# A change to a kernel

A Trainium2 kernel in raw Bass. Each change is traced through the code before it is run; then its result is given, and at the end why.

## The inputs

From the reference program:

~~~python
D_MODEL = 1024
BATCH = 1
SEQ = 512
DEPTH = 2
EPS = 1e-6
ROPE_THETA = 500000.0
Q_BLOCK = 128
D_FF = 2816
NEG_BIG = -1e30
FORCE_SCORE = 1e9
A_HEADS = 6
A_Q_RANK = 192
A_KV_RANK = 128
A_NOPE = 64
A_ROPE = 32
A_V = 64
B_HEADS = 6
B_KV_GROUPS = 2
B_HPG = B_HEADS // B_KV_GROUPS
B_DH = 64
B_ROT = B_DH // 4
CMP_LEN = 32
CMP_STRIDE = 16
SLC_LEN = 64
SLC_TOPN = 16
WINDOW = 512
C_HEADS = 4
C_DH = 32
C_ROT = C_DH // 4
MIX_WIDTH = A_HEADS * A_V + B_HEADS * B_DH + C_HEADS * 2 * C_DH
A_COLS = A_Q_RANK + A_KV_RANK + A_ROPE
B_COLS = B_HEADS * B_DH + 6 * B_KV_GROUPS * B_DH + 3 * B_HEADS
C_COLS = 3 * C_HEADS * 2 * C_DH
IN_COLS = A_COLS + B_COLS + C_COLS
DEPTH_2 = 1
D_MIX = D_MODEL
ATTN_HEAD_DIM = 64
ATTN_HEADS = (D_MIX // 2) // ATTN_HEAD_DIM
ATTN_WIDTH = ATTN_HEADS * ATTN_HEAD_DIM
DILATED_PATTERNS = ((128, 1), (512, 4), (2048, 16))
ALIBI_MAX_BIAS = 8.0
HGRN_KEY_DIM = 128
HGRN_VAL_DIM = 128
HGRN_HEADS = (D_MIX - ATTN_WIDTH) // HGRN_VAL_DIM
def setup_inputs(seed=0):
    out = dict(first_inputs(seed))
    for name, value in second_inputs(seed + 1).items():
        if name != "x":
            out[name + "_2"] = value
    return out
def setup_inputs(seed=0):
    import zlib
    import numpy as np
    out = dict(_drawn_inputs(seed))
    spreads = {}
    factors = {'ffn1_norm': 3.199,
     'mla_q_norm': 8.0,
     'mla_kv_norm': 5.676,
     'nsa_pe_k': 7.491,
     'diff_lk2': 2.71,
     'diff_sub_norm': 3.958,
     'ffn2_norm': 3.801,
     'norm1_w_2': 3.356,
     'attn_q_norm_w_2': 7.552,
     'attn_k_norm_w_2': 8.0,
     'hgrn_lb_fwd_2': 7.317,
     'hgrn_lb_bwd_2': 8.0,
     'hgrn_out_norm_w_2': 5.171,
     'norm2_w_2': 4.223}
    for name, (base, spread) in spreads.items():
        noise = np.random.default_rng([zlib.crc32(name.encode()), seed]).standard_normal(out[name].shape)
        drawn = base * np.exp(spread * noise) if base else spread * noise
        out[name] = jnp.asarray(drawn.astype(out[name].dtype))
    for name, factor in factors.items():
        out[name] = (out[name] * factor).astype(out[name].dtype)
    return out
~~~

## The kernel

This version passes the check below. Parts that the changes do not touch are left out, as marked.

~~~python
import math
import numpy as np
import concourse.bass as bass
from concourse import mybir
F32 = mybir.dt.float32
F32R = mybir.dt.float32r
BF16 = mybir.dt.bfloat16
I32 = mybir.dt.int32
ALU = mybir.AluOpType
ACT = mybir.ActivationFunctionType
AX = mybir.AxisListType
P = 128
D = 1024
T = 512
LAYERS = 2
KC = D // P
NT = T // P
D_FF = 2816
FFN_ITEMS = D_FF // P
# ... lines 20 to 22 left out
A_HEADS, A_QR, A_NOPE, A_ROPE = 6, 192, 64, 32
A_DK = A_NOPE + A_ROPE
B_GROUPS, B_HPG, B_DH = 2, 3, 64
B_HEADS = B_GROUPS * B_HPG
B_ROT = B_DH // 4
CMP_LEN, CMP_STRIDE = 32, 16
# ... lines 29 to 42 left out
SLOTS = 4
ITEM = 3 * D
WCOLS = ITEM // KC
MOE_SLOTS = 8
MIX_ITEMS = 12
# ... lines 48 to 50 left out
SECOND_OUT = FEATURE_ITEMS + TOKEN_ITEMS
# ... lines 52 to 55 left out
COL_FFN1, COL_MIX, COL_FFN2 = 0, 16, 32
# ... lines 57 to 64 left out
SPREAD_AT = COL_DK + 1
ROW_LAM = 0
# ... lines 67 to 73 stand in the diff
C_IOTA = C_INV + 3
N_CONST = C_IOTA + CAP
# ... lines 76 to 78 left out
def constants():
    c = np.zeros((P, N_CONST), np.float32)
    c[:, C_ID:C_ID + P] = np.eye(P)
    for b in range(2):
# ... lines 83 to 93 stand in the diff
    c[:, C_ROWM] = p >= CMP_LEN - 1
    for n, (period, first, rot) in enumerate(((P, 64, A_ROPE), (64, 0, B_ROT), (32, 0, C_ROT))):
        inv = (1.0 / (np.float32(THETA) ** (np.arange(0, rot, 2, dtype=np.float32) / np.float32(rot)))).astype(np.float32)
        for b in range(0, P, period):
# ... lines 98 to 101 left out
    mult = np.zeros(dist.shape)
# ... lines 103 to 113 left out
        self.at, self.own, self.reg, self.rate, self.mark = {}, {}, None, {}, {}
# ... lines 115 to 119 left out
    def next(self, sem, n=1, lag=0):
        self.at[sem.name] = self.at.get(sem.name, 0) + n
        return self.value(sem, self.at[sem.name] - lag)
    def skip(self, sem, n=1):
        self.at[sem.name] = self.at.get(sem.name, 0) + n
# ... lines 125 to 127 left out
    def made(self, sem, lag=0):
# ... lines 129 to 139 left out
def program(nc, ffn_w, mix_w, second_w, moe_w, x_in, pos_in, cols_in, rows_in, const_in, const2_in, out):
# ... lines 141 to 151 left out
    ring = sb("ring", SLOTS * ITEM).rearrange("p (s n) -> p s n", s=SLOTS)
    mix = sb("mix", 18432)
    const = sb("const", N_CONST)
# ... lines 155 to 160 left out
    sq = sb("sq", 2 * T).rearrange("p (b n) -> p b n", b=2)
# ... lines 162 to 168 left out
    bank = [banks[:, b] for b in range(8)]
    def new(*names):
        made = [nc.alloc_semaphore(n) for n in names]
        return made if len(names) > 1 else made[0]
    consts_in, second_in, stored = new("consts_in", "second_in", "stored")
    gains_in, ones_ready, tables_ready = new("gains_in", "ones_ready", "tables_ready")
    chunk_in = [new(f"chunk_in{k}") for k in range(KC)]
    w_in = [new(f"w_in{s}") for s in range(SLOTS)]
    up_in = [new(f"up_in{j}") for j in range(MOE_SLOTS // 2)]
    down_in = [new(f"down_in{j}") for j in range(MOE_SLOTS // 2)]
    met = {e: new(f"met_{e}") for e in ("pe", "act", "dve", "pool")}
    step_dve, step_act, for_act, for_dve = new("step_dve", "step_act", "for_act", "for_dve")
    x_high, x_low, x_squared, x_summed = new("x_high", "x_low", "x_squared", "x_summed")
    sums_ready, mean_ready, root_ready = new("sums_ready", "mean_ready", "root_ready")
    gate_ready, gate_scaled = new("gate_ready", "gate_scaled")
    x2_squared, x2_summed, sums2_ready, x_final = new("x2_squared", "x2_summed", "sums2_ready", "x_final")
# ... lines 185 to 190 stand in the diff
    expert_up, expert_silu, expert_hid = new("expert_up", "expert_silu", "expert_hid")
    hid_turned, hid_copied, y_high = new("hid_turned", "hid_copied", "y_high")
    spread_turned, spread_copied = new("spread_turned", "spread_copied")
    piece_high, piece_split = new("piece_high", "piece_split")
    prod_ready, taken_act, taken_dve = new("prod_ready", "taken_act", "taken_dve")
    rot_ready, cos_done, rope_done = new("rot_ready", "cos_done", "rope_done")
# ... lines 197 to 220 left out
    cst = lambda at, n=1, r=slice(0, P): const[r, at:at + n]
# ... lines 222 to 225 left out
    QA, KA = chunks(0, 6), chunks(3072, 6)
    VA = view(6144, NT * 384, a=NT)
    CQ, CKV = chunks(7680, 2), chunks(8704, 1)
    QB, KB = chunks(9216, 3), view(10752, 4 * 544, a=4)
# ... lines 230 to 232 left out
    QC, KCc = chunks(14248, 2), chunks(15272, 2)
    VC = view(16296, NT * 256, a=NT)
    MORE, QUERY_RMS = view(17320, T), view(17832, T)
    KEYS, WIDE = slice(0, T), slice(T, T + CMP_LEN)
    THIRDS_HI = rounded("thirds_hi", "prob", 0, 6 * T).rearrange("p (b n) -> p b n", b=3)
    LAM, CB = small[:, 0:4], small[:, 4:8]
    MIXED_HI, MIXED_LO = h_lo, h_hi
    SILU, GU = chunks(0, 2), chunks(1024, 2)
    parts = rounded("ffn_parts", "mix", 2048, 14336)
    W_UP = parts[:, 0:8192].rearrange("p (b s n) -> p b s n", b=2, s=2)
    W_DOWN = parts[:, 8192:12288].rearrange("p (b s n) -> p b s n", b=2, s=2)
    SQUARES, SQ_SUM = [mix[:, 0:T], mix[:, 2 * T:3 * T], mix[:, 3 * T:4 * T]], mix[:, T:2 * T]
    FFN_X = [(h_hi, h_lo, parts[:, 12288:14336].rearrange("p (b s n) -> p b s n", b=2, s=2)),
             (rounded("x_parts_high", "prob", 0, KC * T).rearrange("p (k t) -> p k t", k=KC),
              rounded("x_parts_low", "mix", 14336, KC * T).rearrange("p (k t) -> p k t", k=KC),
              rounded("ffn_hidden", "h_lo", 0, 4 * T).rearrange("p (b s n) -> p b s n", b=2, s=2))]
    OUT_HI = [rounded(f"out_hi{n}", "mix", at, D).rearrange("p (k n) -> p k n", k=KC) for n, at in enumerate((7680, 10752, 11776))]
# ... lines 250 to 256 left out
    COS = [table[:, 1024 * n:1024 * n + 512] for n in range(3)]
    SIN = [table[:, 1024 * n + 512:1024 * n + 1024] for n in range(3)]
# ... lines 259 to 281 left out
    TOKENS_HI = [rounded("token_cols0", "mix", 16384, 4 * T), rounded("token_cols1", "prob", 0, 4 * T)]
# ... lines 283 to 324 left out
    def job(terms, p0, rows_, n, dst, scale=None, need=(), free=0, add=False, piece=None):
# ... lines 326 to 328 left out
    def mixer_jobs(b):
        r = []
        def feature(item, c0, m, dst, scale=None):
            at = sum(j["piece"] is not None for j in r)
            cut = lambda a: a[:, (b + item) % SLOTS].rearrange("p (k n) -> p k n", k=KC)[:, :, c0:c0 + m]
            hi = THIRDS_HI[:, (at + 1) % 3][:, 0:KC * m].rearrange("p (k n) -> p k n", k=KC)
            lo = cut(ring_lo)
            r.append(job([t for k in range(KC) for t in in_parts(hi[:, k], lo[:, k], h_hi[:, k], h_lo[:, k])], 0, m, T,
                         [(slice(0, m), dst)], scale, piece=dict(item=b + item, first=c0 == 0, raw=cut(ring), hi=hi, lo=lo)))
        feature(0, 0, 128, CQ[:, 0])
        feature(0, 128, 114, CQ[0:114, 1])
        feature(0, 242, 128, CKV[:, 0])
        for j in range(3):
            feature(1, P * j, P, KB[:, j, KEYS])
        for j in range(3):
            feature(2, P * j, P, QB[:, j], B_DH ** -0.5)
        w = ring[:, (b + MLA_ITEM) % SLOTS, :]
        uq = w[:, 0:1152].rearrange("p (k n) -> p k n", k=2)
        for m in range(A_HEADS):
            r.append(job([(uq[:, 0, 96 * m:96 * m + 96], CQ[:, 0]), (uq[0:96, 1, 96 * m:96 * m + 96], CQ[0:96, 1])],
                         0, 96, T, [(slice(0, 96), QA[0:96, m])], A_DK ** -0.5))
        for m in range(0, A_HEADS, 2):
            r.append(job([(w[:, 1152 + 64 * m:1280 + 64 * m], CKV[:, 0])], 0, P, T,
                         [(slice(64 * e, 64 * e + 64), KA[0:64, m + e]) for e in range(2)]))
        for i in range(NT):
            r.append(job([(CKV[:, 0, i * P:(i + 1) * P], w[:, 1536:1920])], 0, P, 384, [(slice(0, P), VA[:, i])]))
        feature(6, 0, P, KB[:, 3, KEYS])
        for j in range(2):
            feature(6, P + P * j, P, CQ[:, j])
        for j in range(2):
            feature(7, P * j, P, QC[:, j], C_DH ** -0.5)
        feature(7, 256, P, KCc[:, 0])
        feature(8, 0, P, KCc[:, 1])
        for j in range(2):
            feature(8, P + P * j, P, CQ[:, j])
        for n in (2, 5, 8, 21, 24, 27):
            r[n]["free"] = 1
        return r
    def mixed_out(b, his=OUT_HI, values=[(MIXED_HI[:, k, :], MIXED_LO[:, k, :]) for k in range(KC)]):
        r = []
        for q in range(KC):
            item, c0, width = b + q // 3, P * (q % 3), 384 if q < 6 else 256
            cut = lambda a: a[:, item % SLOTS, 0:KC * width].rearrange("p (k n) -> p k n", k=KC)[:, :, c0:c0 + P]
            hi, lo = his[q % len(his)], cut(ring_lo)
            r.append(job([t for k in range(KC) for t in in_parts(hi[:, k], lo[:, k], *values[k])], 0, P, T, x[:, q],
                         add=True, free=int(q in (2, 5, 7)), piece=dict(item=item, first=c0 == 0, raw=cut(ring), hi=hi, lo=lo)))
        return r
    def second_out(b):
        return mixed_out(b, WEIGHTS_HI, list(zip(SECOND_HI, SECOND_LO)))
    SECOND_FEATURES = [X[:, j] for X in (QD, KD, ZF, ZB, HQ) for j in range(4)]
    SECOND_TOKENS = [V[:, :, c:c + 256] for V in (GG, VI, VD) for c in (0, 256)]
    FEATURES = len(SECOND_FEATURES)
    def second_jobs(b):
        r = []
        for f, dst in enumerate(SECOND_FEATURES):
            item, c0, width = b + f // 3, P * (f % 3), 384 if f < 18 else 256
            cut = lambda a: a[:, item % SLOTS, 0:KC * width].rearrange("p (k n) -> p k n", k=KC)[:, :, c0:c0 + P]
            hi, lo = THIRDS_HI[:, f % 3][:, 0:D].rearrange("p (k n) -> p k n", k=KC), cut(ring_lo)
            r.append(job([t for k in range(KC) for t in in_parts(hi[:, k], lo[:, k], h_hi[:, k, :], h_lo[:, k, :])], 0, P, T, dst,
                         free=int(f % 3 == 2 or f == FEATURES - 1), piece=dict(item=item, first=c0 == 0, raw=cut(ring), hi=hi, lo=lo)))
        for n, dst in enumerate(SECOND_TOKENS):
            item = b + FEATURE_ITEMS + n
            cut = lambda a: a[:, item % SLOTS, 0:KC * 256].rearrange("p (k n) -> p k n", k=KC)
            hi, lo = TOKENS_HI[n % 2].rearrange("p (k n) -> p k n", k=KC), cut(ring_lo)
# ... lines 393 to 397 left out
    def two(sides, to, first=True, last=True, gate=(None, None), bias=None):
        return dict(tiles=[t for t, _ in sides], vs=[v for _, v in sides], to=to, first=first, last=last, gate=gate, bias=bias, at=0)
    def in_order(pairs):
        at = -1
        for u in pairs:
            at += u["first"]
            u["at"] = at
        return pairs
    def causal(q, k, v):
        return [dict(q=q[:, i * P:(i + 1) * P], k=k[:, 0:(i + 1) * P], n=(i + 1) * P, mask=(tri16, i * P),
                     blocks=i + 1, rows=P) for i in range(NT)], [v(j) for j in range(NT)]
    def mixer_pairs():
# ... lines 410 to 417 left out
        for j in range(B_HPG):
            gates = lambda w: [[GATE[:, i, 3 * (g * B_HPG + j) + w:3 * (g * B_HPG + j) + w + 1] for i in range(NT)] for g in range(B_GROUPS)]
            half = [slice(64 * g, 64 * g + 64) for g in range(B_GROUPS)]
            r.append(two([([dict(q=QB[s, j, i * P:(i + 1) * P], k=KCMP[s, :], n=N_CMP, mask=(cmp16(i), 0), blocks=1, rows=N_CMP)
                            for i in range(NT)], [VCMP[0:N_CMP, g, :]]) for g, s in enumerate(half)], 3 + j, True, False, gates(0)))
# ... lines 423 to 431 stand in the diff
            sides = []
            for m in (2 * n, 2 * n + 1):
                s = slice(64 * (m % 2), 64 * (m % 2) + 64)
                sides.append(([dict(q=QD[s, n, i * P:(i + 1) * P], k=KD[s, n], n=T, mask=None, blocks=NT, rows=P) for i in range(NT)],
# ... lines 436 to 444 left out
    def normed_pairs(pairs, a, lag):
        u = pairs_done(pairs, a, lag)
        return u if u is not None and u["to"] >= 6 else None
    HB = view(16384, 2 * 896, a=2)
# ... lines 449 to 469 stand in the diff
    projected = lambda n: n if n < 9 else n - len(LATENT_JOBS)
# ... lines 471 to 483 left out
    per_layer = 2 * FFN_ITEMS + MIX_ITEMS
# ... lines 485 to 495 left out
    for l in range(LAYERS):
        released += [release(down_split, 1) for n in range(FFN_ITEMS)]
        jobs = mixer_jobs(0)
# ... lines 499 to 508 left out
    def _(sp):
        def load(n, src):
            if n >= SLOTS:
                sp.wait_ge(*released[n - SLOTS])
            sp.dma_start(ring[:, n % SLOTS, :], src).then_inc(w_in[n % SLOTS], 16)
        def load_loop(n, src, trips):
            with sp.Fori(1, 1 + trips) as i:
                for r in range(SLOTS):
                    done, v = released[n + r]
                    each = released[n + r + 1][1] - v
                    sp.wait_ge(done, (i - 1) * (SLOTS * each) + v)
                    sp.dma_start(ring[:, (n + r) % SLOTS, :],
                                 src[bass.ds(i * SLOTS + r, 1)].rearrange("a p n -> (a p) n")).then_inc(w_in[(n + r) % SLOTS], 16)
        def load_ffn(n, src):
            for r in range(2 if n == 0 else 0, SLOTS):
                load(n + r, src[r])
            load_loop(n, src, FFN_TRIPS)
# ... lines 526 to 535 stand in the diff
        for l in range(LAYERS):
            b = l * per_layer
            load_ffn(b, ffn_w[2 * l])
            for r in range(MIX_ITEMS):
                load(b + FFN_ITEMS + r, mix_w[l, r])
            load_ffn(b + FFN_ITEMS + MIX_ITEMS, ffn_w[2 * l + 1])
        for r in range(SECOND_ITEMS):
            if r == SECOND_ITEMS - 1:
                sp.wait_ge(attended, LAYERS + 1)
            load(base_second + r, second_w[r])
        STEPS = MOE_SLOTS // 2
        def up_loads(j, src):
            if j < len(MOE_PAIR):
                sp.dma_start(MOE_PAIR[j][:, 0:4096], src[:, 0:4096]).then_inc(up_in[j], 16)
# ... lines 550 to 587 left out
    def _(pool):
        c = Count()
        pool.memset(ones, 1.0).then_inc(ones_ready, 1)
        pool.wait_ge(ones_ready, 1)
        def mixer_inputs(b):
            pieces_ = [j["piece"] for j in mixer_jobs(b) if j["piece"]]
            turns, done = turned_pairs(), c.at.get(rope_done.name, 0)
            def low(*list_):
                for n in list_:
                    q = pieces_[n]
                    pool.wait_ge(piece_high, c.next(piece_high))
                    pool.wait_ge(cos_done, c.made(cos_done))
# ... lines 600 to 606 stand in the diff
                    pool.tensor_tensor(X, X, cos, ALU.mult).then_inc(cos_done, c.one(cos_done))
            low(0, 1)
            low(2, 3, 4, 5, 6)
            if b == FFN_ITEMS:
# ... lines 611 to 614 left out
            pool.wait_ge(rope_done, done + 1)
            for m in range(A_HEADS):
                last = pool.tensor_copy(KA[64:96, m], CQ[64:96, 1])
# ... lines 618 to 638 stand in the diff
                if lows and a in LOWS_AT:
# ... lines 640 to 646 left out
        def out_low(q):
            pool.wait_ge(piece_high, c.next(piece_high))
            pool.tensor_tensor(q["lo"], q["raw"], q["hi"].bitcast(F32), ALU.subtract).then_inc(piece_split, 1)
        def up_low(base, n):
            w, s = ring[:, (base + n) % SLOTS, 0:2048], W_UP[:, n % 2]
            pool.wait_ge(w_high, c.next(w_high))
            pool.tensor_tensor(s[:, 1], w, s[:, 0].bitcast(F32), ALU.subtract).then_inc(up_split, 1)
        def down_low(base, n):
            w, s = ring[:, (base + n) % SLOTS, 2048:3072], W_DOWN[:, n % 2]
# ... lines 656 to 662 stand in the diff
            for j in mixed_out(b)[len(LOWS_AT):]:
                out_low(j["piece"])
            up_low(base, 0)
            up_low(base, 1)
            down_low(base, 0)
        def ffn(base):
            for n in range(SLOTS):
                up_low(base, n + 2)
                down_low(base, n + 1)
            with pool.Fori(0, FFN_TRIPS) as i:
                c.loop(i, {w_high: 2 * SLOTS})
                for r in range(SLOTS):
                    up_low(base, r + 2)
                    down_low(base, r + 1)
                c.looped(FFN_TRIPS)
            for n in range(SLOTS * (FFN_TRIPS + 1), FFN_ITEMS - 1):
                if n + 2 < FFN_ITEMS:
                    up_low(base, n + 2)
                down_low(base, n + 1)
# ... lines 682 to 693 left out
            pool.tensor_tensor(q["lo"], q["raw"], q["hi"].bitcast(F32), ALU.subtract).then_inc(piece_split, 1)
# ... lines 695 to 708 left out
        for m in range(H_HEADS):
            for n, w in enumerate(LEVELS):
# ... lines 711 to 713 left out
                for d in range(2):
# ... lines 715 to 719 left out
                    pool.tensor_tensor(DD[d][:, n % 2].rearrange("p (i j w) -> p i j w", i=NT, w=2 * w), v,
                                       v[:, :, :, r:r + 1].to_broadcast([P, NT, 64 // w, 2 * w]), ALU.subtract).then_inc(diff_ready, 1)
# ... lines 722 to 728 left out
    def _(act):
        c = Count()
# ... lines 731 to 740 stand in the diff
                act.wait_ge(chunk_in[k], 16)
            else:
                act.wait_ge(after, c.next(after))
            act.activation(hi[:, k], x[:, k], ACT.Copy, scale=col(gain + k)).then_inc(x_high, 1)
# ... lines 745 to 753 left out
        def ffn_start(base, gain, after):
# ... lines 755 to 763 stand in the diff
            down_high(base, 0)
        def mixed(b, base, gain):
            lows = [j["piece"] for j in mixed_out(b)]
            done = c.at.get(prod_ready.name, 0)
            def high(n):
# ... lines 769 to 772 left out
                act.activation(q["hi"], q["raw"], ACT.Copy).then_inc(piece_high, 1)
# ... lines 774 to 791 left out
        def ffn(base):
            def silu(n):
                act.wait_ge(gate_scaled, c.next(gate_scaled))
                act.activation(SILU[:, n % 2], SILU[:, n % 2], ACT.Silu).then_inc(silu_ready, 1)
            def next_up_high(n):
                act.wait_ge(up_ready, c.next(up_ready))
                up_high(base, n)
            for n in range(SLOTS):
                silu(n)
                next_up_high(n + 2)
# ... lines 802 to 810 stand in the diff
                for r in range(SLOTS):
                    silu(r)
                    next_up_high(r + 2)
                    down_high(base, r + 1)
                c.looped(FFN_TRIPS)
            for n in range(SLOTS * (FFN_TRIPS + 1), FFN_ITEMS):
                silu(n)
                if n + 2 < FFN_ITEMS:
                    next_up_high(n + 2)
                else:
                    c.skip(up_ready)
                if n + 1 < FFN_ITEMS:
                    down_high(base, n + 1)
        def attention(pairs, PT, highs=(), behind=None):
            steps = NT * len(pairs)
            turns, sums = c.at.get(pT_ready.name, 0), c.at.get(pv_ready.name, 0)
# ... lines 827 to 1170 left out
    def _(pe):
        c = Count()
        mm = nc.tensor.matmul
# ... lines 1174 to 1176 left out
        def first_pair(outs, parts, hi, lo, ready, sums=True):
# ... lines 1178 to 1190 left out
        def arrived(n):
            pe.wait_ge(w_in[n % SLOTS], c.next(w_in[n % SLOTS], 16))
        def transposed(src):
            for q in range(KC):
                pe.wait_ge(fold_copied, c.next(fold_copied, 1, lag=2))
                for i in range(NT):
# ... lines 1197 to 1203 stand in the diff
            rope0 = c.at.get(rope_done.name, 0)
            for n in range(3):
                c.skip(w_in[(b + n) % SLOTS], 16)
            def taken(n):
                if n in LATENT_JOBS:
                    pe.wait_ge(taken_act, act0 + n - LATENT_JOBS[0] + 1)
                else:
                    pe.wait_ge(taken_dve, dve0 + projected(n) + 1)
            def product(*list_):
                for n in list_:
                    j = jobs[n]
                    if j["piece"]:
                        pe.wait_ge(piece_split, c.next(piece_split))
                    if n > 3:
                        taken(n - 4)
# ... lines 1219 to 1231 stand in the diff
                    pe.wait_ge(cmp_copied, c.next(cmp_copied))
                if t == 2:
                    pe.wait_ge(values_act, c.next(values_act, 2, lag=1))
                if t == 3:
                    pe.wait_ge(values_dve, c.next(values_dve, 2, lag=1))
# ... lines 1237 to 1242 left out
            product(2, 3)
            for g, s in enumerate(mla_groups(l)):
                for k, (v, squares) in enumerate(s["src"]):
# ... lines 1246 to 1268 stand in the diff
            pe.wait_ge(rope_done, rope0 + 2)
# ... lines 1270 to 1281 left out
            for g in range(B_GROUPS):
                mm(bank[6][64 * g:64 * g + 64, 64:64 + N_CMP], w[0][0:64, 2048:2112], HID[0:64, g], start=True, stop=True)
# ... lines 1284 to 1315 stand in the diff
            def terms(n, at):
# ... lines 1317 to 1348 left out
        def second_inputs(b):
            jobs = second_jobs(b)
            act0, dve0 = c.at.get(taken_act.name, 0), c.at.get(taken_dve.name, 0)
            def taken(n):
                if n < FEATURES:
                    pe.wait_ge(taken_dve, dve0 + n + 1)
                else:
                    pe.wait_ge(taken_act, act0 + n - FEATURES + 1)
# ... lines 1357 to 1426 left out
        def attention(pairs, PT, early=None):
# ... lines 1428 to 1472 left out
            for a in range(steps + VALUES + 9):
# ... lines 1474 to 1484 left out
                if u:
                    pe.wait_ge(o_squared, c.next(o_squared))
                    mm(bank[4 + u["at"] % 2], cst(C_BLK, P), QC[:, u["to"] - 6], start=True, stop=True).then_inc(o_sums, 1)
# ... lines 1488 to 1490 left out
            c.skip(o_mean, len(normed))
            c.skip(o_done, 1 + pairs[-1]["at"])
        for l in range(LAYERS):
            b = l * per_layer
            ffn(b, *FFN_X[0])
            b += FFN_ITEMS
            mixer_inputs(l, b)
            meet(pe, c, "pe")
            mixed(b + OUT_ITEM)
            ffn(b + MIX_ITEMS, *FFN_X[1])
# ... lines 1501 to 1504 left out
        for m in range(H_HEADS):
            for n, w in enumerate(LEVELS):
                pe.wait_ge(lvl_ready, c.next(lvl_ready))
                pe.wait_ge(lvl_put, c.next(lvl_put, 1, lag=2))
# ... lines 1509 to 1542 left out
        outs, taken = second_out(base_second + SECOND_OUT), c.at.get(taken_dve.name, 0)
# ... lines 1544 to 1651 left out
        def experts_down(n):
            pe.wait_ge(hid_copied, c.next(hid_copied))
            pe.wait_ge(down_in[n % 4], c.next(down_in[n % 4], EXPERT_LANDED[n % 4]))
            for s in range(2):
                for e in range(2):
                    half = slice(64 * e, 64 * e + 64)
# ... lines 1658 to 1693 left out
    def _(dve):
        c = Count()
        V = nc.vector
        def step(ins):
            ins.then_inc(step_dve, c.one(step_dve))
            dve.wait_ge(step_dve, c.made(step_dve))
# ... lines 1700 to 1708 stand in the diff
            for part in TWO_PI:
                step(V.scalar_tensor_tensor(ang, rnd, -part, ang, ALU.mult, ALU.add))
            step(V.tensor_scalar(tmp, ang, math.pi / 2, None, ALU.add))
            step(V.tensor_scalar(rnd, tmp, math.pi, -2 * math.pi, ALU.is_gt, ALU.mult))
# ... lines 1713 to 1719 stand in the diff
            V.tensor_copy(mask16[:, 2 * P:], cst(C_CMP, NT * N_CMP))
        def x_rest(gain, hi, lo, *list_):
            for k in list_:
                dve.wait_ge(x_high, c.next(x_high))
                V.scalar_tensor_tensor(lo[:, k], x[:, k], col(gain + k), hi[:, k].bitcast(F32), ALU.mult, ALU.subtract).then_inc(x_low, 1)
# ... lines 1725 to 1734 left out
        def second_inputs():
# ... lines 1736 to 1751 left out
            def head_scale(j):
                dve.wait_ge(head_root, j + 1)
                step(V.reciprocal(HEAD_RMS[j % 2], HEAD_RMS[j % 2]))
                X = SECOND_FEATURES[j]
# ... lines 1756 to 1785 left out
        def mixer_inputs(l):
            jobs, turns = mixer_jobs(0), turned_pairs()
            done, turned_ = c.at.get(prod_ready.name, 0), c.at.get(values_turned.name, 0)
            lam_init = 0.8 - 0.6 * math.exp(-0.3 * l)
            def take(*list_):
                for n in list_:
# ... lines 1792 to 1795 left out
                        dve.wait_ge(values_turned, turned_ + VALUE_JOBS.index(n) - 1)
# ... lines 1797 to 1809 stand in the diff
                dve.wait_ge(values_turned, turned_ + t + 1)
# ... lines 1811 to 1816 left out
            V.tensor_copy(KB[:, 0:2, WIDE], cols[:, pe0:pe0 + 2 * CMP_LEN].rearrange("p (a n) -> p a n", a=2)).then_inc(tails_ready, 1)
# ... lines 1818 to 1820 left out
            V.tensor_reduce(LAM[:, 0:2], lp.rearrange("p (a n) -> p a n", a=2), AX.X, ALU.add).then_inc(for_act, 1)
# ... lines 1822 to 1827 left out
            for g in groups:
                dve.wait_ge(mla_root, c.next(mla_root))
                step(V.reciprocal(g["rms"], g["rms"]))
# ... lines 1831 to 1846 stand in the diff
            take(22)
# ... lines 1848 to 1860 stand in the diff
            step(V.tensor_tensor(LAM[:, 2:3], LAM[:, 0:1], LAM[:, 1:2], ALU.subtract))
            V.tensor_scalar(LAM[:, 3:4], LAM[:, 2:3], -1.0, -lam_init, ALU.mult, ALU.add)
            dve.wait_ge(for_dve, c.next(for_dve))
            step(V.tensor_scalar(GATE, GATE, 1.0, None, ALU.add))
# ... lines 1865 to 1874 stand in the diff
            take(30)
            take_values(3)
            c.skip(prod_ready, len(jobs))
# ... lines 1878 to 1883 left out
        def hidden_parts(n, hidden):
# ... lines 1885 to 1888 left out
            V.tensor_tensor(g[:, 1], GU[:, n % 2], g[:, 0].bitcast(F32), ALU.subtract).then_inc(gu_ready, c.one(gu_ready))
        def add_down(scale):
            for q in range(KC):
# ... lines 1892 to 1898 stand in the diff
                hidden_parts(n + 1, hidden)
            if rest:
                x_rest(gain, hi, lo, *range(KC))
                x_sum(*range(1, KC))
            x_scale()
            gate_part(0)
            hidden_parts(0, hidden)
            for n in range(SLOTS):
                both(n)
                if n < len(aside):
                    aside[n]()
            with dve.Fori(0, FFN_TRIPS) as i:
                c.loop(i, {gate_ready: SLOTS, silu_ready: SLOTS, up_ready: SLOTS, gu_ready: SLOTS, down_ready: SLOTS * KC,
                           down_used: SLOTS * KC, step_dve: 2 * SLOTS})
                for r in range(SLOTS):
                    both(r)
                c.looped(FFN_TRIPS)
            gate_part(FFN_ITEMS - 1)
            hidden_parts(FFN_ITEMS - 1, hidden)
            add_down(0.5)
            add_down(0.5)
# ... lines 1920 to 1929 left out
        def attention(pairs, PT, factor=1.0, gain=None, behind=None):
            steps = NT * len(pairs)
            sums, turns = c.at.get(pv_ready.name, 0), c.at.get(pT_ready.name, 0)
# ... lines 1933 to 1965 left out
                    V.tensor_tensor(SECOND_LO[u["to"]], o, SECOND_HI[u["to"]].bitcast(F32), ALU.subtract).then_inc(o_done, 1)
                elif u["to"] >= 6:
                    dve.wait_ge(pv_ready, sums + NT * (pairs.index(u) + 1))
                    V.tensor_copy(KCc[:, u["to"] - 6], o).then_inc(o_raw, 1)
                else:
                    dve.wait_ge(o_high, c.next(o_high))
                    V.tensor_tensor(MIXED_LO[:, u["to"]], o, MIXED_HI[:, u["to"]].bitcast(F32), ALU.subtract).then_inc(o_done, 1)
            for a in range(steps + VALUES + 9):
# ... lines 1974 to 1987 left out
                    V.tensor_scalar(rms, bank[4 + u["at"] % 2], 1.0 / (64 * factor ** 2), EPS / factor ** 2, ALU.mult, ALU.add).then_inc(o_mean, 1)
                    c.skip(o_done)
                for part in range(NT):
                    u = normed_pairs(pairs, a, 6 + part)
                    if u:
                        if part == 0:
                            dve.wait_ge(o_root, c.next(o_root))
                        cut = slice(P * part, P * part + P)
# ... lines 1996 to 2001 left out
                if u:
                    dve.wait_ge(o_high, c.next(o_high))
                    V.tensor_tensor(MIXED_LO[:, u["to"]], KCc[:, u["to"] - 6], MIXED_HI[:, u["to"]].bitcast(F32), ALU.subtract).then_inc(o_done, 1)
            c.skip(pT_ready, 2 * steps)
# ... lines 2006 to 2017 stand in the diff
            if m < H_HEADS:
# ... lines 2019 to 2035 left out
        for m in range(H_HEADS):
# ... lines 2037 to 2043 left out
            def product(n):
                w, at = LEVELS[n], n % 2
                for d in range(2):
                    dve.wait_ge(decay_ready, c.next(decay_ready))
                    if w > 1:
                        V.tensor_tensor(halves(LEVEL_KEYS[:, at], w)[d], halves(k[d], w)[d], halves(EE[0][:, at], w)[d], ALU.mult)
                V.tensor_tensor(LEVEL_QUERIES[:, at], q, rms if w == 1 else EE[1][:, at], ALU.mult).then_inc(lvl_ready, 1)
# ... lines 2051 to 2217 left out
    ffn_w = np.stack([units(a[f"ffn{f}_wg"][l], a[f"ffn{f}_wu"][l], a[f"ffn{f}_wd"][l]) for l in range(LAYERS) for f in (1, 2)])
# ... lines 2219 to 2276 left out
    const, const2 = constants()
    arrays = dict(
        ffn_w=ffn_w, mix_w=np.stack(mixes), second_w=second, moe_w=moe_w,
# ... lines 2280 to 2288 left out
~~~

## The check

Each version is built for the chip and then run in the instruction-level simulator with its race detector on. The run must end, and the outputs must be finite and agree with the reference within bounds. A version can fail by a data race, a semaphore race, a deadlock, NaN or inf, wrong values, a read of memory that it has not written, or a refusal by the build. The simulator fills memory that was never written with NaN and refuses most reads of bytes that still belong to an earlier tile.

## Change 1, to the kernel above

~~~diff
--- before.py
+++ after.py
@@ -67,7 +67,7 @@
 ROW_OUT = LAYERS * 4 * C_DH
 N_ROWS = ROW_OUT + H_DK + 56
 C_ID, C_BLK, C_TRI = 0, 128, 256
-C_RA, C_RB, C_RC = 384, 512, 640
+C_SIGN, C_RC = 384, 640
 C_CMP = 768
 C_ROWM = C_CMP + NT * N_CMP
 C_INV = C_ROWM + 1
@@ -83,11 +83,10 @@
         c[64 * b:64 * b + 64, C_BLK + 64 * b:C_BLK + 64 * b + 64] = 1
     p = np.arange(P)
     c[:, C_TRI:C_TRI + P] = np.where(p[None, :] <= p[:, None], 0, NEG)
-    for at, period, first, half in ((C_RA, P, 64, 16), (C_RB, 64, 0, 8), (C_RC, 32, 0, 4)):
+    for n, (period, first, half) in enumerate(((P, 64, 16), (64, 0, 8), (32, 0, 4))):
+        c[:, C_SIGN + n] = 1
         for b in range(0, P, period):
-            for i in range(half):
-                c[b + first + half + i, at + b + first + i] = -1
-                c[b + first + i, at + b + first + half + i] = 1
+            c[b + first:b + first + half, C_SIGN + n] = -1
     for i in range(NT):
         last = np.arange(N_CMP) * CMP_STRIDE + CMP_LEN - 1
         c[:, C_CMP + i * N_CMP:C_CMP + (i + 1) * N_CMP] = np.where(last[None] <= (i * P + p)[:, None], 0, NEG)
@@ -185,6 +184,7 @@
     head_squared, head_sums, head_mean, head_root = new("head_squared", "head_sums", "head_mean", "head_root")
     column_ready, column_copied, gains_ready = new("column_ready", "column_copied", "gains_ready")
     forget_ready, forget_gated, log_ready = new("forget_ready", "forget_gated", "log_ready")
+    first_up_in = new("first_up_in")
     w_high, up_split, down_split = new("w_high", "up_split", "down_split")
     up_ready, silu_ready, gu_ready, down_ready, down_used = new("up_ready", "silu_ready", "gu_ready", "down_ready", "down_used")
     y_ready, y_copied = new("y_ready", "y_copied")
@@ -423,9 +423,9 @@
             for w in (1, 2):
                 r.append(two([causal(QB[s, j], KB[s, 1 + w], lambda t, g=g, w=w: VB[:, t, 128 * (w - 1) + 64 * g:128 * (w - 1) + 64 * g + 64])
                               for g, s in enumerate(half)], 3 + j, False, w == 2, gates(w)))
-        for n in range(A_HEADS // 2):
-            r.append(two([causal(QA[0:96, m], KA[0:96, m], lambda j, m=m: VA[:, j, 64 * m:64 * m + 64]) for m in (2 * n, 2 * n + 1)], n))
-        return in_order(r)
+        heads = [two([causal(QA[0:96, m], KA[0:96, m], lambda j, m=m: VA[:, j, 64 * m:64 * m + 64]) for m in (2 * n, 2 * n + 1)], n)
+                 for n in range(A_HEADS // 2)]
+        return in_order(heads[:1] + r + heads[1:])
     def dilated_pairs():
         r = []
         for n in range(E_HEADS // 2):
@@ -449,21 +449,22 @@
     OUT_BANKS = (0, 1, 6, 7, 4, 5, 3, 1)
     HIGHS_AT, LOWS_AT = (57, 59, 61), (58, 60, 62)
     def row_of(pairs, a):
-        return a % NT
+        return NT - 1 - a % NT if a < NT else a % NT
     def mla_groups(l):
         a = COL_MLAQ + 2 * l
         return [dict(src=[(CQ[:, 0], sq[:, 0]), (CQ[0:64, 1], sq[0:64, 1])], gain=[col(a), col(a + 1, slice(0, 64))], rms=QUERY_RMS, width=A_QR),
                 dict(src=[(CKV[:, 0], MORE)], gain=[col(COL_MLAKV + l)], rms=MORE, width=128)]
+    SWAPPED = [[(i + half) % (2 * half) if i < 2 * half else i for i in range(32)] for half in (16, 8, 4)]
     def turned_pairs():
         s, a = slice(64, 96), slice(0, 96)
-        r = [(CQ[s, 1], const[s, C_RA + 64:C_RA + 96], 0, 1)]
-        r += [(KB[:, j, KEYS], cst(C_RB, P), 1, 3 + j) for j in (0, 2)]
-        r += [(QB[:, j], cst(C_RB, P), 1, 6 + j) for j in range(3)]
-        r += [(QA[a, m], const[a, C_RA:C_RA + 96], 0, 9 + m) for m in range(A_HEADS)]
-        r += [(KB[:, 3, KEYS], cst(C_RB, P), 1, 22)]
-        r += [(X, cst(C_RC, P), 2, 25 + n) for n, X in enumerate((QC[:, 0], QC[:, 1], KCc[:, 0], KCc[:, 1]))]
+        r = [(CQ[s, 1], 0, 1)]
+        r += [(KB[:, j, KEYS], 1, 3 + j) for j in (0, 2)]
+        r += [(QB[:, j], 1, 6 + j) for j in range(3)]
+        r += [(QA[a, m], 0, 9 + m) for m in range(A_HEADS)]
+        r += [(KB[:, 3, KEYS], 1, 22)]
+        r += [(X, 2, 25 + n) for n, X in enumerate((QC[:, 0], QC[:, 1], KCc[:, 0], KCc[:, 1]))]
         cut = lambda t, X: t[X.start_partition():X.start_partition() + X.shape[0], :]
-        return [(X, R, cut(COS[k], X), cut(SIN[k], X), n) for X, R, k, n in r]
+        return [(X, SWAPPED[k], cut(COS[k], X), cut(SIN[k], X), n) for X, k, n in r]
     TURNED_VALUES = [VB[:, :, 0:P], VB[:, :, P:2 * P], VC[:, :, 0:P], VC[:, :, P:2 * P]]
     VALUE_JOBS = (23, 24, 29, 30)
     LATENT_JOBS = range(9, 22)
@@ -526,10 +527,11 @@
             for r in range(SLOTS * (FFN_TRIPS + 1), FFN_ITEMS):
                 load(n + r, src[r])
         sp.dma_start(cols, cols_in).then_inc(gains_in, 16)
-        load(0, ffn_w[0, 0])
+        sp.dma_start(ring[:, 0, 0:2048], ffn_w[0, 0][:, 0:2048]).then_inc(first_up_in, 16)
         for k in range(KC):
             sp.dma_start(x[:, k], x_in[:, k]).then_inc(chunk_in[k], 16)
         load(1, ffn_w[0, 1])
+        sp.dma_start(ring[:, 0, 2048:ITEM], ffn_w[0, 0][:, 2048:ITEM]).then_inc(w_in[0], 16)
         sp.dma_start(mix[:, 16384:16384 + T].bitcast(I32), pos_in).then_inc(consts_in, 16)
         for dst, src in ((rows, rows_in), (const, const_in)):
             sp.dma_start(dst, src).then_inc(consts_in, 16)
@@ -600,7 +602,7 @@
                     pool.tensor_tensor(q["lo"], q["raw"], q["hi"].bitcast(F32), ALU.subtract).then_inc(piece_split, 1)
             def cosine(*list_):
                 for n in list_:
-                    X, R, cos, sin, job_ = turns[n]
+                    X, swap, cos, sin, from_ = turns[n]
                     pool.wait_ge(piece_split, c.next(piece_high, 0))
                     pool.wait_ge(cos_done, c.made(cos_done))
                     pool.wait_ge(rot_ready, c.next(rot_ready))
@@ -618,21 +620,21 @@
             last.then_inc(key_copied, 1)
             pool.wait_ge(key_copied, c.next(key_copied))
             low(8)
-            cosine(2, 3, 4)
-            low(9, 10, 11)
-            cosine(5, 6, 7)
-            low(12)
+            cosine(2, 3, 4, 5, 6, 7)
+            low(9)
             cosine(8, 9)
-            low(13)
+            low(10)
             cosine(10, 11)
-            low(14)
+            low(11, 12)
             cosine(12)
+            low(13, 14)
+            cosine(13)
             low(15)
-            cosine(13)
+            cosine(14)
             low(16)
-            cosine(14)
+            cosine(15)
             low(17)
-            cosine(15, 16)
+            cosine(16)
             c.skip(rope_done, len(turns))
         def attention(pairs, lows=()):
             for a in range(NT * len(pairs)):
@@ -656,7 +658,10 @@
             pool.wait_ge(w_high, c.next(w_high))
             pool.tensor_tensor(s[:, 1], w, s[:, 0].bitcast(F32), ALU.subtract).then_inc(down_split, 1)
         def ffn_start(base):
-            up_low(base, 0)
+            if base:
+                up_low(base, 0)
+            else:
+                c.skip(w_high)
             up_low(base, 1)
             down_low(base, 0)
         def mixed(b, base):
@@ -731,10 +736,15 @@
         def arrived(n):
             act.wait_ge(w_in[n % SLOTS], c.next(w_in[n % SLOTS], 16))
         def up_high(base, n):
-            arrived(base + n)
+            if base + n:
+                arrived(base + n)
+            else:
+                act.wait_ge(first_up_in, 16)
             act.activation(W_UP[:, n % 2, 0], ring[:, (base + n) % SLOTS, 0:2048], ACT.Copy).then_inc(w_high, 1)
         def down_high(base, n):
             act.wait_ge(down_ready, c.next(down_ready, KC, lag=2 * KC))
+            if base + n == 0:
+                arrived(0)
             act.activation(W_DOWN[:, n % 2, 0], ring[:, (base + n) % SLOTS, 2048:3072], ACT.Copy).then_inc(w_high, 1)
         def x_part(k, gain, hi, after=None):
             if after is None:
@@ -755,9 +765,11 @@
             up_high(base, 0)
             if base:
                 act.wait_ge(up_ready, c.next(up_ready, 0))
-            up_high(base, 1)
+                up_high(base, 1)
             for k in range(KC):
                 x_part(k, gain, h_hi, after)
+            if base == 0:
+                up_high(base, 1)
             for k in range(KC):
                 x_square(k)
             x_root()
@@ -802,9 +814,10 @@
                 down_high(base, n + 1)
                 if base == 0 and n == SLOTS - 1:
                     for m in range(3):
-                        for part in (SIN, COS):
-                            act.wait_ge(for_act, c.next(for_act))
-                            last = act.activation(part[m], part[m], ACT.Sin)
+                        act.wait_ge(for_act, c.next(for_act))
+                        act.activation(SIN[m], SIN[m], ACT.Sin, scale=cst(C_SIGN + m))
+                        act.wait_ge(for_act, c.next(for_act))
+                        last = act.activation(COS[m], COS[m], ACT.Sin)
                     last.then_inc(tables_ready, 1)
             with act.Fori(0, FFN_TRIPS) as i:
                 c.loop(i, {gate_scaled: SLOTS, up_ready: SLOTS, down_ready: SLOTS * KC, **{s: 16 for s in w_in}})
@@ -1197,7 +1210,7 @@
                     last = nc.tensor.transpose(bank[4 + q % 2][:, P * i:P * i + P], src(q, i), ident)
                 last.then_inc(fold_ready, 1)
         def mixer_inputs(l, b):
-            jobs, turns = mixer_jobs(b), turned_pairs()
+            jobs = mixer_jobs(b)
             if l == 0:
                 pe.wait_ge(consts_in, 48)
             act0, dve0 = c.at.get(taken_act.name, 0), c.at.get(taken_dve.name, 0)
@@ -1219,13 +1232,6 @@
                     for k, (w, r) in enumerate(j["terms"]):
                         last = mm(bank[n % 4][0:j["rows"], 0:j["n"]], w, r, start=k == 0, stop=k == len(j["terms"]) - 1)
                     last.then_inc(prod_ready, 1)
-            def rotate(*list_):
-                for n in list_:
-                    X, R, cos, sin, from_ = turns[n]
-                    taken(from_)
-                    pe.wait_ge(rope_done, c.next(rope_done, 1, lag=2))
-                    p0, r = X.start_partition(), X.shape[0]
-                    mm(bank[4 + n % 2][p0:p0 + r, :], R, X, start=True, stop=True).then_inc(rot_ready, 1)
             def turn_values(t):
                 taken(VALUE_JOBS[t])
                 if t == 0:
@@ -1246,23 +1252,15 @@
                     pe.wait_ge(mla_squared, c.next(mla_squared))
                     last = mm(bank[6 + g], ones[0:squares.shape[0], :], squares, start=k == 0, stop=k == len(s["src"]) - 1)
                 last.then_inc(mla_sums, 1)
-            product(4)
-            rotate(0, 1)
-            product(5)
+            product(4, 5)
             pe.wait_ge(mla_mean, c.next(mla_mean, 2))
             for i in range(NT):
                 last = nc.tensor.transpose(bank[6][:, 32 * i:32 * i + 18], CQ[96:114, 1, P * i:P * i + P], ident[96:114, 96:114])
             last.then_inc(gate_turned, 1)
-            product(6)
-            rotate(2)
-            product(7)
-            rotate(3)
-            product(8)
-            rotate(4)
+            product(6, 7, 8)
             pe.wait_ge(mla_normed, c.next(mla_normed, 3))
             arrived(b + MLA_ITEM)
             product(*range(9, 22))
-            rotate(5)
             w = [ring[:, (b + CMP_ITEM + part) % SLOTS, :] for part in range(2)]
             for part in range(2):
                 arrived(b + CMP_ITEM + part)
@@ -1284,32 +1282,20 @@
             for g in range(B_GROUPS):
                 last = mm(bank[7][0:N_CMP, 64 + 64 * g:128 + 64 * g], HID[64:128, g], w[1][64:128, 2048:2112], start=True, stop=True)
             last.then_inc(cmp_ready, 1)
-            rotate(6, 7)
-            product(23)
-            rotate(8, 9)
-            product(24)
-            rotate(10, 11)
-            product(25)
-            rotate(12)
+            product(23, 24, 25)
             turn_values(0)
             product(26)
             turn_values(1)
-            rotate(13)
-            product(27)
-            rotate(14)
-            product(28)
-            rotate(15)
-            product(29)
-            rotate(16)
-            product(30)
+            product(27, 28, 29, 30)
             turn_values(2)
             turn_values(3)
+            c.skip(rope_done, len(turned_pairs()))
             c.skip(taken_act, len(LATENT_JOBS))
             c.skip(taken_dve, len(jobs) - len(LATENT_JOBS))
             for n in range(6, 9):
                 c.skip(w_in[(b + n) % SLOTS], 16)
         def mixed(b):
-            jobs, order = mixed_out(b), (6, 7, 3, 4, 5, 0, 1, 2)
+            jobs, order = mixed_out(b), (0, 6, 7, 3, 4, 5, 1, 2)
             freed, taken = c.at.get(o_done.name, 0), c.at.get(taken_dve.name, 0)
             exps = c.at.get(probs_ready.name, 0)
             steps = NT * len(mixer_pairs())
@@ -1700,9 +1686,6 @@
         posf, ang, rnd, tmp = (mix[:, 16384 + T * n:16384 + T * n + T] for n in range(4))
         def rope_tables(n):
             s, k = SIN[n], COS[n]
-            if n == 0:
-                dve.wait_ge(consts_in, 48)
-                step(V.tensor_copy(posf, posf.bitcast(I32)))
             step(V.tensor_scalar(ang, posf, cst(C_INV + n), None, ALU.mult))
             step(V.tensor_scalar(rnd, ang, 1 / (2 * math.pi), ROUND, ALU.mult, ALU.add))
             step(V.tensor_scalar(rnd, rnd, -ROUND, None, ALU.add))
@@ -1713,7 +1696,9 @@
             step(V.tensor_tensor(tmp, tmp, rnd, ALU.add))
             V.tensor_scalar(s, ang, SIN_MAX, -SIN_MAX, ALU.min, ALU.max).then_inc(for_act, 1)
             V.tensor_scalar(k, tmp, SIN_MAX, -SIN_MAX, ALU.min, ALU.max).then_inc(for_act, 1)
-        def masks():
+        def positions():
+            dve.wait_ge(consts_in, 48)
+            step(V.tensor_copy(posf, posf.bitcast(I32)))
             V.tensor_tensor(G12, cols[:, COL_FINAL:COL_FINAL + KC], cols[:, COL_N1:COL_N1 + KC], ALU.mult).then_inc(gains_ready, 1)
             V.tensor_copy(ident16, ident)
             V.tensor_copy(tri16, cst(C_TRI, P))
@@ -1797,13 +1782,27 @@
                     for r, dst in jobs[n]["dst"]:
                         V.scalar_tensor_tensor(dst, bank[n % 4][r, 0:jobs[n]["n"]], jobs[n]["scale"] or 1.0, rms[r, :],
                                                ALU.mult, ALU.mult).then_inc(taken_dve, 1)
+            act0, dve0 = l * len(LATENT_JOBS), l * (len(jobs) - len(LATENT_JOBS) + KC)
+            turn0 = l * len(turns)
+            def swapped(n):
+                X = turns[n][0]
+                return sq[X.start_partition():X.start_partition() + X.shape[0], n % 2]
+            def spin(*list_):
+                for n in list_:
+                    from_ = turns[n][4]
+                    if from_ in LATENT_JOBS:
+                        dve.wait_ge(taken_act, act0 + from_ - LATENT_JOBS[0] + 1)
+                    else:
+                        dve.wait_ge(taken_dve, dve0 + projected(from_) + 1)
+                    if n > 1:
+                        dve.wait_ge(rope_done, turn0 + n - 1)
+                    V.stream_shuffle(swapped(n), turns[n][0], turns[n][1]).then_inc(rot_ready, 1)
             def rope(*list_):
                 for n in list_:
-                    X, R, cos, sin, from_ = turns[n]
-                    p0, r = X.start_partition(), X.shape[0]
-                    t = sq[p0:p0 + r, n % 2]
-                    dve.wait_ge(rot_ready, c.next(rot_ready))
-                    step(V.tensor_tensor(t, bank[4 + n % 2][p0:p0 + r, :], sin, ALU.mult))
+                    X, swap, cos, sin, from_ = turns[n]
+                    t = swapped(n)
+                    dve.wait_ge(rot_ready, turn0 + n + 1)
+                    step(V.tensor_tensor(t, t, sin, ALU.mult))
                     dve.wait_ge(cos_done, c.next(cos_done))
                     V.tensor_tensor(X, X, t, ALU.add).then_inc(rope_done, 1)
             def take_values(t):
@@ -1831,16 +1830,28 @@
                 for (v, squares), gain in zip(g["src"], g["gain"]):
                     V.scalar_tensor_tensor(v, v, gain, g["rms"][0:v.shape[0], :], ALU.mult, ALU.mult).then_inc(mla_normed, 1)
             take(4)
+            spin(0, 1)
             rope(0, 1)
             take(5)
+            spin(2)
             dve.wait_ge(gate_turned, c.next(gate_turned))
             V.tensor_copy(GATE, bank[6][:, 0:P].rearrange("p (i n) -> p i n", i=NT)[:, :, 0:18]).then_inc(gate_copied, 1)
             take(6)
+            spin(3)
             rope(2)
             take(7)
+            spin(4)
             rope(3)
             take(8)
+            spin(5)
             rope(4, 5)
+            spin(6, 7)
+            rope(6)
+            spin(8)
+            rope(7)
+            spin(9)
+            rope(8, 9)
+            spin(10, 11)
             dve.wait_ge(cmp_ready, c.next(cmp_ready))
             for g in range(B_GROUPS):
                 V.tensor_copy(CB[:, g:g + 1], bank[6 + g][:, 32:33]).then_inc(cmp_bias, 1)
@@ -1848,13 +1859,13 @@
             dve.wait_ge(cmp_ready, c.next(cmp_ready))
             V.tensor_copy(KCMP, bank[6][:, 64:64 + N_CMP])
             V.tensor_copy(VCMP[0:N_CMP], bank[7][0:N_CMP, 64:192].rearrange("p (a n) -> p a n", a=2)).then_inc(cmp_copied, 1)
-            rope(6, 7)
+            rope(10, 11)
+            spin(12)
             take(23)
-            rope(8, 9)
+            rope(12)
             take(24)
-            rope(10, 11)
             take(25)
-            rope(12)
+            spin(13)
             take(26)
             take_values(1)
             dve.wait_ge(for_dve, c.next(for_dve))
@@ -1865,10 +1876,13 @@
             step(V.reciprocal(GATE, GATE))
             g0 = GATE[:, 0, 0:3 * B_HEADS:3]
             V.tensor_scalar(g0, g0, cst(C_ROWM), None, ALU.mult)
+            spin(14)
             rope(13)
             take(27)
+            spin(15)
             rope(14)
             take(28)
+            spin(16)
             rope(15)
             take(29)
             rope(16)
@@ -1892,7 +1906,10 @@
                 dve.wait_ge(down_ready, c.next(down_ready))
                 dve.wait_ge(down_used, c.made(down_used, lag=KC - 1))
                 V.scalar_tensor_tensor(x[:, q], bank[4 + q % 4], scale, x[:, q], ALU.mult, ALU.add).then_inc(down_used, c.one(down_used))
-        def ffn(gain, hi, lo, hidden, rest=True, aside=()):
+        def ffn(base, gain, hi, lo, hidden, rest=True, aside=()):
+            if not base:
+                dve.wait_ge(w_high, 1)
+                V.tensor_tensor(W_UP[:, 0, 1], ring[:, 0, 0:2048], W_UP[:, 0, 0].bitcast(F32), ALU.subtract).then_inc(up_split, 1)
             def both(n):
                 gate_part(n + 1)
                 add_down(0.5)
@@ -2006,12 +2023,13 @@
             c.skip(pv_ready, steps)
         for l in range(LAYERS):
             lam_init = 0.8 - 0.6 * math.exp(-0.3 * l)
-            ffn(COL_FFN1 + 8 * l, *FFN_X[0], aside=() if l else (lambda: rope_tables(0), lambda: rope_tables(1), lambda: rope_tables(2), masks))
+            ffn(l * per_layer, COL_FFN1 + 8 * l, *FFN_X[0],
+                aside=() if l else (positions, lambda: rope_tables(0), lambda: rope_tables(1), lambda: rope_tables(2)))
             mixer_inputs(l)
             meet(dve, c, "dve")
             attention(mixer_pairs(), turned_keys(l * per_layer + FFN_ITEMS + MIX_ITEMS), 1.0 - lam_init, col(COL_SUB + l))
             mixed(COL_FFN2 + 8 * l, *FFN_X[1][0:2])
-            ffn(COL_FFN2 + 8 * l, *FFN_X[1], rest=False)
+            ffn(l * per_layer + FFN_ITEMS + MIX_ITEMS, COL_FFN2 + 8 * l, *FFN_X[1], rest=False)
         second_inputs()
         meet(dve, c, "dve")
         def gates(m):
~~~

### Trace

1. The hunks, in order.
- Constants: `C_RA/C_RB/C_RC` matrices become sign columns `C_SIGN+n`; `C_RC` stays in the layout.
- New semaphore `first_up_in`.
- `mixer_pairs`: `heads[:1] + r + heads[1:]`. `row_of` is reversed for a < 4.
- `SWAPPED` lists; `turned_pairs` drops R.
- SP: ring slot 0 is loaded in two parts.
- Pool: `cosine`/`low` order; `ffn_start` skips `up_low(0)` for base 0.
- ACT: `up_high`, `down_high`, the `ffn_start` order, Sin with `scale=cst(C_SIGN+m)`.
- PE: `rotate` removed; `mixed` order begins with 0.
- DVE: `positions` replaces the head of `rope_tables(0)` and `masks`; `spin` writes `sq` by `stream_shuffle`; `ffn` takes `base` and splits W_UP of item 0; the `aside` tuple changes; the ffn calls get a base.

2. Sign and swap. The old matrix gave out[first+i] = -X[first+half+i] and out[first+half+i] = +X[first+i]. The new one swaps halves and uses -sin in the first half: `c[b + first:b + first + half, C_SIGN + n] = -1`. For half = 8, partitions 32 to 47 of a 64-row head are swapped too, where a zero frequency should make sin 0; the lines that place `C_INV` are partly left out. ACT's scale is a [128,1] operand, which ScalarE takes. Const bytes reach ACT through `consts_in`, the DVE wait in `positions`, then `for_act`. The signs agree.

3. Does a shuffle overwrite `sq` while it is still in use? `spin(n)` waits `rope_done >= turn0+n-1`, which is rope n-2 done, the last reader of slot n%2. spin(2) needs 1 after rope(0,1); spin(3) needs 2; spin(8) needs 7 after rope(6); spin(14) needs 13 after rope(12); spin(16) needs 15 after rope(14). The MLA squares in `sq` were read by PE before `mla_root`, on which DVE waits. The reuse is closed.

4. Does Pool alter X before the shuffle reads it? `cosine` waits `rot_ready`, which the shuffle itself increments. X is written by a take, and `spin` waits `taken_act` or `taken_dve`. In layer 1, dve0 = 18+8 = 26, namely 18 mixer takes and KC = 8 output takes. That closes.

5. Pool order against DVE. cosine(8,9) follows low(9), job 22, whose hi slot was last used by piece 6. DVE's rope(8,9) comes before take(22), and low(9) does not need that take. cosine(12) follows low(12), piece 12, whose slot is freed by job 22. cosine(16) follows low(17), piece 17, whose slot is freed by job 27, taken earlier. No cycle appears there in the printed lines.

6. Pair order. Steps are now 0-3 for head pair 0, with C and B next and two head pairs last. `mixed` order (0,6,7,3,4,5,1,2) matches `at` 0..7. The reversal of the first four rows rests on every engine calling `row_of`; those lines are left out.

7. Split load. `first_up_in` gets 16 for columns 0:2048 and `w_in[0]` gets 16 for the rest. ACT waits `first_up_in` in up_high(0,0) and takes `arrived(0)` in down_high(0,0), so `w_in[0]` is counted once.

8. `up_split` for item 0 comes from DVE and for item 1 from Pool. DVE waits `w_high` 1, Pool waits `w_high` 2. Does anything order DVE's increment before Pool's? ACT issues up_high(0,1) after the eight x parts and waits on nothing from DVE. A PE wait for `up_split >= 1` could be met by Pool's increment. The PE wait and whatever precedes it (perhaps `x_low`) are left out, so this is a possible semaphore race, not a certain one.

9. Asides against ACT's Sin block. Before, `aside` was (tables 0, tables 1, tables 2, masks), run after both(0), both(1), both(2), both(3). Now it is (positions, tables 0, tables 1, tables 2), so tables 2 runs after both(3):
`both(n)` then `if n < len(aside): aside[n]()`.
Each table increments `for_act` twice.

10. The ACT side, base 0. In `for n in range(SLOTS)` it does `silu(n)`, `next_up_high(n+2)`, `down_high(n+1)`, and at n = 3 the Sin block, which waits `for_act` six times. By then ACT has issued silu 0 to 3, so `silu_ready` reaches 4. silu(4) stands in the Fori loop, after the Sin block.

11. The DVE side, by hand. hidden_parts(0) takes silu 0; both(0) ends in hidden_parts(1), then positions. both(1) uses silu 2-1 = item 1's successor, item 2, then tables 0 (`for_act` 2). both(2) uses item 3, `silu_ready` 4, then tables 1 (`for_act` 4). both(3) calls `gate_part(4)`, add_down and `hidden_parts(n + 1, hidden)` with n+1 = 4. That product needs SILU of item 4, thus `silu_ready` 5.

12. Is that silu wait really inside `both`? The body of `hidden_parts` is partly left out. But the DVE loop, whose only body is four `both(r)`, counts `silu_ready: SLOTS`, so each `both` consumes one. With gate_part(0) before the first loop, both(3) consumes the fifth. The item's gate cannot enter GU before its Silu.

13. The two together: ACT waits for `for_act` 5, which only `rope_tables(2)` gives; DVE reaches that only after both(3), which waits for `silu_ready` 5; ACT gives that only after the Sin block. Queues are in order on both engines (the Trainium skill, PSUM page, calls ScalarE and VectorE strict FIFO). In the former version tables 2 came after both(2), needing only `silu_ready` 4, so the six increments arrived. No other engine increments `for_act` here in the printed lines.

14. Weighing. The cycle of steps 9 to 13 stands on every schedule in the first ffn of layer 0. The `up_split` sharing of step 8 comes earlier in time but depends on left-out PE waits. The forecast is a hang: ACT on `for_act`, DVE on `silu_ready`, with PE, Pool and SP stalling behind them.

Verdict before the run: it deadlocks (chance of passing: 4 in 100).

### Result

The version failed with a semaphore race.

~~~text
SemaphoreRace: Pool (I-581) increments semaphore 159:up_split from 1 to 2 and is not ordered after PE (I-4283)'s wait for it >= 1, which can be met by DVE (I-16742) (incremented it to 1) and also by this update: on hardware the wait may pass after either.
~~~

## Trying a fix

Step 8 found it: PE's wait for `up_split` >= 1 expects DVE's first increment, but Pool's I-581 is ordered after neither. Pool must follow DVE's increment. Steps 9 to 13 also show `rope_tables(2)` one `both` late, so both slips are mended.

~~~diff
--- before.py
+++ after.py
@@ -663,4 +663,5 @@
             else:
                 c.skip(w_high)
+                pool.wait_ge(up_split, 1)
             up_low(base, 1)
             down_low(base, 0)
@@ -2025,5 +2026,5 @@
             lam_init = 0.8 - 0.6 * math.exp(-0.3 * l)
             ffn(l * per_layer, COL_FFN1 + 8 * l, *FFN_X[0],
-                aside=() if l else (positions, lambda: rope_tables(0), lambda: rope_tables(1), lambda: rope_tables(2)))
+                aside=() if l else (lambda: (positions(), rope_tables(0)), lambda: rope_tables(1), lambda: rope_tables(2)))
             mixer_inputs(l)
             meet(dve, c, "dve")
~~~

Pool's second `up_split` increment now follows DVE's first, and so does `down_split`, which frees ring slot 0 that DVE reads. DVE needs only `w_high` 1, so no cycle arises. The third table again follows `both(2)`, giving six `for_act` increments before `silu_ready` 5 is needed. No count changes. The remaining risk lies in the new rotation, pair and row orders, which no run has yet reached and which rest partly on left-out lines. Chance of passing: 76 in 100.

The patched version failed with a data race.

~~~text
RaceCondition: Single-core race (core 0)
READ(ones) without proper synchronization with prior op WRITE(ones) which is Pool instruction #5, but this READ is only synchronized with Pool instructions through #4.
Prior Instruction I-578 :  PL Memset out=[dt.float32@ones_set:[[128, 128], [1, 128]]] mode=Const constant=1065353216  update:S[ones_ready]++1
Current Instruction I-4349 :  PE Matmult wait:S[x_summed]>=7 out=[dt.float32@banks_set+3584:[[4096, 128], [1, 512]]] in=[dt.float32@mix_set+512:[[18432, 128], [1, 512]], dt.float32@ones_set:[[128, 128], [1, 128]]] start_tensor_calc=True stop_tensor_calc=True tile_size=(128, 128) tile_position=(0, 0)  update:S[sums_ready]++1
~~~

### A second try, on top of the first

The first try stopped the reported `up_split` race; the run now shows a missing order which that race hid. Pool's instruction 5, I-578, sets `ones` and raises `ones_ready` to 1. PE's I-4349 reads `ones` after waiting for `x_summed` >= 7, but PE is synchronized with Pool only through instruction 4. Of the printed lines only Pool waits for `ones_ready`. Before the change, Pool's first `up_split` increment came after the memset, so PE's wait for it carried that order. The change moved the increment to DVE, which needs only `w_high` 1 and has not waited for Pool. Pool's own wait for `up_split` orders Pool after DVE, never the reverse. PE itself can wait for `ones_ready` before its first read; placed at its start, the wait also covers the later products with `ones`.

~~~diff
--- before.py
+++ after.py
@@ -1185,4 +1185,5 @@
     def _(pe):
         c = Count()
+        pe.wait_ge(ones_ready, 1)
         mm = nc.tensor.matmul
         def x_sums():
~~~

`ones_ready` is raised once, by Pool's memset, before any Pool wait in the printed lines. PE's wait for 1 is therefore satisfiable, adds no cycle and leaves every count alone; it orders all reads of `ones` on PE. The cure for the `aside` order stays as it was and has not been reached by a run. What remains is the risk in the rotation, the pair order and the reversed rows, whose surrounding waits are partly left out. Chance of passing: 77 in 100.

The patched version passed the check.

The check passes with three patches: Pool's wait for `up_split`, PE's wait for `ones_ready`, and `positions` joined to `rope_tables(0)`. Two races were shown and cured; the stall was never reached, so its hunk is unproven alone. That PE's `up_split` wait had ordered `ones` rests on left-out lines. The version was not run on a chip. Pool's `up_low(base, 1)` can no longer overlap DVE's split. DVE could instead wait for `ones_ready` before its split.

## Why change 1 failed

Step 8 and the first try have the first fault. Its rule is the message's: an update that could also satisfy a wait must be ordered after that wait or after the increments it counted. Before the change every `up_split` increment came from Pool's `up_low`, in one strict FIFO queue, which kept them in order.

The second fault has a rule of its own. A semaphore increment on a compute instruction also passes on its engine's earlier compute work and whatever that engine waited for earlier. When an increment moves to another engine, each order that rode on it has to be supplied again.

A chip is exposed too. If Pool finished first, PE's wait for 1 could pass and, unless another of PE's left-out waits holds it back, PE could read `W_UP[:, 0, 1]` before DVE had written it. The PSUM page of the Trainium skill says engine-attached updates fire on completion, and its overview says engines synchronize only through semaphores. ACT handles eight x parts before item 1, but that sets no order between DVE and Pool. No run shows wrong values on a chip.

The trace in hindsight. Step 8 had the first fault. Step 14 lost it by calling it dependent on "left-out PE waits" and ranking the hang first. The printed code showed the two unordered producers: `c.skip(w_high)` leaves Pool waiting only on ACT. PE's wait itself is left out, but the first count of `up_split` had marked item 0's low half, so a wait for 1 was to be expected; the message confirms it. The missing order holds on every schedule, and it concerns item 0, while the cycle of steps 9 to 13 needs four `both` calls to have been reached. Step 14 itself noted that the race comes earlier.

No step asked what else Pool's first increment had ordered. The memset of `ones` stands before it in Pool's program, and the run after the first try showed PE reading `ones` without that order.

Step 7 followed the split load but did not ask about a third order. `down_split` frees ring slot 0, whose first 2048 columns DVE now reads for its split. The printed lines alone do not show that read ordered before Pool's first `down_split`, which lets SP load the slot again. Pool's wait for `up_split` in the first try supplies this order directly.

Steps 9 to 13 recount correctly: `both(3)` needs `silu_ready` 5, ACT has given 4, and the last two of six `for_act` increments come from `rope_tables(2)` after it. That fault is likely real, but no run shows it. The patched version lacks it: `positions` shares an aside with `rope_tables(0)`, so the third table follows `both(2)`, which needs only `silu_ready` 4.

To carry over. When one of several increments of a counting semaphore moves to another engine, check each wait that the moved one was to satisfy: an increment left behind that could also satisfy it must be ordered after that wait or after the increments that it counts, directly or through other engines. If it is ordered after neither, the wait is already a race, and it outranks a stall that lies later in the program. Check also what earlier work of the old engine that increment had ordered for its waiter, such as a memset, and give that order a wait of its own.
